# A change to a kernel

A Trainium2 kernel in raw Bass. Each change is traced through the code before it is run; then its result is given, and at the end why.

## The inputs

From the reference program:

~~~python
D_MODEL = 1024
BATCH = 1
SEQ = 512
DEPTH = 2
N_HEADS = 16
HEAD_DIM = D_MODEL // N_HEADS
D_FF = -(-8 * D_MODEL // (3 * 256)) * 256
N_A_LAYERS = DEPTH // 2
N_B_LAYERS = DEPTH - N_A_LAYERS
BLOCK = 128
ROPE_THETA = 10000.0
NORM_EPS = 1e-6
DILATED_BRANCHES = ((128, 1), (512, 4), (2048, 16))
DEPTH_2 = 1
CHUNK = 64
D_SHORT = D_MODEL
D_CONF = D_MODEL
SHORT_K = 3
CONF_K = 31
D_FF_2 = -(-8 * D_MODEL // (3 * 256)) * 256
N_MOD = 6
EPS = 1e-6
LN_EPS = 1e-5
SPLITS = (D_SHORT, 2 * D_SHORT, 3 * D_SHORT,
          3 * D_SHORT + D_CONF, 3 * D_SHORT + 2 * D_CONF,
          3 * D_SHORT + 2 * D_CONF + D_MODEL)
D_IN = 3 * D_SHORT + 2 * D_CONF + 2 * D_MODEL
_drawn_inputs = setup_inputs
def setup_inputs(seed=0):
    out = dict(first_inputs(seed))
    for name, value in second_inputs(seed + 1).items():
        if name != "x":
            out[name + "_2"] = value
    return out
def setup_inputs(seed=0):
    import zlib
    import numpy as np
    out = dict(_drawn_inputs(seed))
    spreads = {}
    factors = {'norm_mix': 3.285,
     'norm_kv': 8.0,
     'norm_ffn': 2.92,
     'norm_final': 2.728,
     'norm_mix_g_2': 3.016,
     'conv_conf_b_2': 27.103,
     'conf_ln_g_2': 51.937,
     'conf_ln_b_2': 183.037,
     'norm_ffn_g_2': 3.701}
    for name, (base, spread) in spreads.items():
        noise = np.random.default_rng([zlib.crc32(name.encode()), seed]).standard_normal(out[name].shape)
        drawn = base * np.exp(spread * noise) if base else spread * noise
        out[name] = __import__('jax').numpy.asarray(drawn.astype(out[name].dtype))
    for name, factor in factors.items():
        out[name] = (out[name] * factor).astype(out[name].dtype)
    return out
~~~

## The kernel

This version passes the check below. Parts that the changes do not touch are left out, as marked.

~~~python
from contextlib import ExitStack
import numpy as np
import concourse.bass as bass
from concourse import mybir
F32 = mybir.dt.float32
F32R = mybir.dt.float32r
BF16 = mybir.dt.bfloat16
ALU = mybir.AluOpType
ACT = mybir.ActivationFunctionType
P = 128
SEQ = 512
D = 1024
KD = D // P
HEADS = 16
HD = 64
PAIRS = HEADS // 2
DFF = 2816
FT = DFF // P
PARTS = (8, 8, 6)
SHORT_K = 3
CONF_K = 31
EPS = 1e-6
LN_EPS = 1e-5
BLK = 128
NB = SEQ // BLK
NEG = -1e30
U_QKV = (0, 50)
U_WO = (12, 62)
U_FFN = (16, 66, 140)
U_CONF, U_SHORT, U_GA, U_GB, U_CO, U_OUT = 100, 108, 120, 128, 132, 136
ADA_TILES = PARTS[0] + KD + PARTS[1]
assert ADA_TILES * 2 == 48
U_END = U_FFN[2] + (2 * FT + len(PARTS) * KD) // 2
CHUNKS = ((0, 384), (384, 768), (768, 1280))
OFF_K = {3: 0, 2: 128, 1: 384, 0: 768}
OFF_Q = {0: 0, 1: 128, 2: 384, 3: 768}
TRI = 1280
C_ID, C_ONE, C_NTRI, C_NONE, C_MASK, C_PERM, C_COS, C_SIN, C_COUNT = 0, 128, 256, 384, 512, 640, 768, 1280, 1792
C_ALL = C_COUNT + TRI
V_MIX0, V_MIX1, V_KV, V_FFN0, V_FFN1, V_FIN, V_MIX2, V_CB, V_LG, V_LB, V_FFN2, V_FIN2, V_C, V_ADA = (
    0, 8, 16, 24, 32, 40, 48, 56, 64, 72, 80, 88, 96, 104)
V_SW = V_ADA + 48
V_CW = V_SW + KD * SHORT_K
V_ALL = V_CW + KD * CONF_K
M_SH1, M_SC1, M_G1, M_SH2, M_SC2, M_G2 = 0, 8, 16, 24, 32, 40
ND = 21
NV_OPS = ND + 1
NP_OPS = 2 * (CONF_K - ND) - 1
def constants():
# ... lines 50 to 65 left out
    t[:, C_COS:C_COS + SEQ] = np.tile(np.cos(angle), (4, 1))
    t[:, C_SIN:C_SIN + SEQ] = np.tile(np.sin(angle), (4, 1))
# ... lines 68 to 76 left out
def wait(eng, sem, value):
    if isinstance(value, int) and value <= 0:
        return
    eng.wait_ge(sem, value)
def wait_apart(eng, sem, value, passed):
    eng.wait_ge(sem, value)
    if not isinstance(value, int):
        eng.sem_inc(passed, 1)
def loop(eng, lo, hi, body, peel=False):
    if peel:
        body(lo)
        lo += 1
    with eng.Fori(lo, hi) as i:
        body(i)
def build_program(nc, x_t, const_d, vec_d, stream, ada_w, out_t):
    with ExitStack() as ctx:
        def sb(name, shape, dt=F32, stack=ctx):
            return stack.enter_context(nc.sbuf_tensor(name, shape, dt))
        def sem(name):
            return ctx.enter_context(nc.semaphore(name))
# ... lines 97 to 99 left out
        raw = [sb(f"raw{s}", [P, KD, P]) for s in range(2)]
        wh = [sb(f"wh{s}", [P, KD, P], F32R) for s in range(2)]
        wl = [sb(f"wl{s}", [P, KD, P], F32R) for s in range(2)]
# ... lines 103 to 135 left out
        PADC = CONF_K - 1
        PADS = SHORT_K - 1
# ... lines 138 to 141 left out
        G = [ctx.enter_context(nc.psum_tensor(f"G{s}", [P, SEQ], F32)) for s in range(2)]
        Z = [ctx.enter_context(nc.psum_tensor(f"Z{s}", [P, SEQ], F32)) for s in range(3)]
        O = ctx.enter_context(nc.psum_tensor("O", [P, SEQ], F32))
        T = ctx.enter_context(nc.psum_tensor("T", [P, SEQ], F32))
        M = ctx.enter_context(nc.psum_tensor("M", [P, SEQ], F32))
# ... lines 147 to 149 left out
        w_hi, w_lo = sem("w_hi"), sem("w_lo")
# ... lines 151 to 163 left out
        x_hi, x_lo = sem("x_hi"), sem("x_lo")
# ... lines 165 to 177 left out
        silu, a_raw, a_hi, a_lo = sem("silu"), sem("a_raw"), sem("a_hi"), sem("a_lo")
# ... lines 179 to 186 left out
        centred, ln_t, ln_s, u_hi, u_lo = [sem(n) for n in ("centred", "ln_t", "ln_s", "u_hi", "u_lo")]
        mix_t, mix_hi, mix_lo = sem("mix_t"), sem("mix_hi"), sem("mix_lo")
        done, stored = sem("done"), sem("stored")
        passed = sem("passed")
        block = ctx.enter_context(nc.Block())
        def f32(ap):
            return ap.bitcast(F32)
        def tile(buf, n):
            return buf[:, n, :] if isinstance(n, int) else buf[:, bass.ds(n, 1), :].rearrange("p a s -> p (a s)")
        def col(buf, n):
            return buf[:, n:n + 1] if isinstance(n, int) else buf[:, bass.ds(n, 1)]
# ... lines 198 to 201 left out
        S_IN, S_FFN0, S_MID, S_FFN1, S_FIN, S_MIX2, S_MEAN, S_VAR, S_FFN2, S_OUT = range(10)
        @block.sync
        def _(eng):
            def load(u, s):
                wait(eng, w_lo, 2 * (u - 1) + s + 1)
                g = 2 * u + s
                src = stream[g] if isinstance(g, int) else stream[bass.ds(g, 1)].rearrange("a p k c -> (a p) k c")
                eng.dma_start(raw[s][:, :, :], src).then_inc(landed[s], 16)
            eng.dma_start(vec[:, :], vec_d).then_inc(in_vec, 16)
            load(0, 0)
            for n in range(KD):
                eng.dma_start(h[:, n, :], x_t[:, n, :]).then_inc(in_h[n], 16)
                if n == 1:
                    load(0, 1)
            eng.dma_start(con[:, :], const_d).then_inc(in_con, 16)
            def load_ada(j, s):
                wait(eng, ada_sum, j - 1)
                src = ada_w[j] if isinstance(j, int) else ada_w[bass.ds(j, 1)].rearrange("a p k c -> (a p) k c")
                eng.dma_start(araw[s][:, :, :], src).then_inc(ada_land[s], 16)
            at = 1
            for which in range(2):
                u, j = U_FFN[which], ADA_TILES * which
                with eng.Fori(at, u) as v:
                    load(v, 0)
                    load(v, 1)
                def beside_up(w):
                    for s in range(2):
                        load(2 * w + u + s, 0)
                        load(2 * w + u + s, 1)
                        load_ada(2 * w + j + s, s)
                loop(eng, 0, PARTS[0] // 2, beside_up, peel=which == 0)
                u, j = u + PARTS[0], j + PARTS[0]
                with eng.Fori(0, KD // 2) as w:
                    for s in range(2):
                        load(w + u, s)
                        load_ada(2 * w + j + s, s)
                u, j = u + KD // 2, j + KD
                with eng.Fori(0, PARTS[1] // 2) as w:
                    beside_up(w)
                at = u + PARTS[1]
            with eng.Fori(at, U_END) as v:
                load(v, 0)
                load(v, 1)
            for n in range(KD):
                eng.wait_ge(done, n + 1)
                eng.dma_start(out_t[:, n, :], h[:, n, :]).then_inc(stored, 16)
            eng.wait_ge(stored, 16 * KD)
        @block.scalar
        def _(eng):
            def split_hi(u, s):
                if isinstance(u, int) and u >= U_END:
                    return
                wait(eng, landed[s], 16 * (u + 1))
                wait(eng, used, 2 * (u - 1) + s + 1)
                eng.activation(wh[s][:, :, :], raw[s][:, :, :], ACT.Copy).then_inc(w_hi, 1)
            def square(n, s, count, src, ready, value):
                wait_apart(eng, ready, value, passed)
                if not isinstance(count, int) or count > 1:
                    wait_apart(eng, sq_added, count - 1, passed)
                eng.activation(sq[s][:, :], tile(src, n), ACT.Square).then_inc(sq_ready, 1)
            def residual(u0, rnd, gains=None, gains2=None, gains_sq=None, last=False):
                def pair(u):
                    for s in range(2):
                        n = 2 * (u - u0) + s
                        split_hi(u + 1, s)
                        wait_apart(eng, evac[s], u + 1, passed)
                        if gains is not None:
                            eng.activation(tile(xh, n), tile(h, n), ACT.Copy,
                                           scale=col(vec, gains + n)).then_inc(x_hi, 1)
                        if gains2 is not None:
                            eng.activation(tile(x2h, n), tile(h, n), ACT.Copy,
                                           scale=col(vec, gains2 + n)).then_inc(x2_hi, 1)
                        square(n, s, 8 * rnd + n, h, evac[s], u + 1)
                        if gains_sq is not None:
                            wait_apart(eng, sq2_added, n + 1, passed)
                            eng.activation(tmp[s][:, :], tile(h, n), ACT.Square,
                                           scale=col(vec, gains_sq + n)).then_inc(sq2_ready, 1)
                with eng.Fori(u0, u0 + KD // 2 - last) as u:
                    pair(u)
                if last:
                    pair(u0 + KD // 2 - 1)
            def attention(layer):
                base = PAIRS * layer
                def slot(i, par, gemm=True, attn=True):
                    p = 2 * i + par
                    a, gp = p - 1, p + base
                    def step(j):
                        g = 3 * par + j
                        return U_QKV[layer] + 3 * i + g // 2, g % 2
                    def split(j):
                        if gemm:
                            u, s = step(j)
                            split_hi(u + 1, s)
# ... lines 295 to 305 left out
                    def weights_a(hh):
                        n = 3 * (2 * a + hh)
                        for c, (lo, hi) in enumerate(CHUNKS):
                            eng.wait_ge(cum, n + c + 1)
                            eng.activation(wa[:, lo:hi], Z[c][:, 0:hi - lo], ACT.Exp).then_inc(w_exp, 1)
                    def exp_b(hh):
                        eng.wait_ge(zneg, 2 * a + hh + 1)
                        for b in range(NB):
                            o, w = OFF_Q[b], BLK * (b + 1)
                            eng.activation(ez[:, o:o + w], sp[:, o:o + w], ACT.Exp, bias=small[:, 4 + b:5 + b],
                                           accum_out=small[:, 8 + b:9 + b]).then_inc(p_exp, 1)
                    def copy_b(hh):
                        for c in (0, 2):
                            lo, hi = CHUNKS[c]
                            eng.wait_ge(p_tr, 3 * (2 * a + hh) + c + 1)
                            eng.activation(sp[:, lo:hi], Z[c][:, 0:hi - lo], ACT.Copy).then_inc(p_cp_a, 1)
                    def copy_hi(dst, j):
                        if layer == 0:
                            u, s = step(j)
                            eng.wait_ge(evac[s], u + 1)
                        else:
                            eng.wait_ge(roped, 2 * p + j + 1)
                        eng.activation(dst[par][:, :], qkv[j][:, :], ACT.Copy).then_inc(qk_hi, 1)
                    def values():
                        eng.wait_ge(v_tr, gp)
                        eng.activation(vn[1 - par][:, :, :].rearrange("p b d -> p (b d)"), T[:, :],
                                       ACT.Copy).then_inc(v_nat, 1)
                    def out_hi():
                        wait_apart(eng, pv_done, 2 * gp, passed)
                        eng.activation(tile(yh, a), O[:, :], ACT.Copy).then_inc(o_hi, 1)
# ... lines 336 to 378 left out
                slot(PAIRS // 2, 0, gemm=False)
            def ffn(which, hid, last):
                u, f = U_FFN[which], FT * which
                for part, nt in enumerate(PARTS):
                    with eng.Fori(u, u + nt) as v:
                        n = v - u
                        split_hi(v + 1, 0)
                        if which < 2:
                            eng.wait_ge(evac[0], v + 1)
                            eng.activation(si[:, :], gs[:, :], ACT.Silu).then_inc(silu, 1)
                            split_hi(v + 1, 1)
                            wait_apart(eng, a_raw, n + f + 1, passed)
                            eng.activation(tile(hid, n), af[:, :], ACT.Copy).then_inc(a_hi, 1)
                        else:
                            eng.wait_ge(used, 2 * v + 1)
                            eng.wait_ge(evac[1], v)
                            eng.activation(sgt[:, :], G[0][:, :], ACT.Silu).then_inc(evac[0], 1)
                            split_hi(v + 1, 1)
                            wait_apart(eng, evac[1], v + 1, passed)
                            eng.activation(tile(hid, n), csb[:, :], ACT.Copy).then_inc(a_hi, 1)
                    u, f = u + nt, f + nt
                    if part < len(PARTS) - 1:
                        with eng.Fori(u, u + KD // 2) as v:
                            split_hi(v + 1, 0)
                            split_hi(v + 1, 1)
                    else:
                        last(u)
                    u += KD // 2
            def modulated(shift, dst, before):
                with eng.Fori(0, KD // 2) as i:
                    for s in range(2):
                        n = 2 * i + s
                        wait_apart(eng, mod_t, n + before + 1, passed)
                        eng.activation(tile(dst, n), tmp[s][:, :], ACT.Identity,
                                       bias=col(modc, shift + n)).then_inc(x_hi, 1)
            eng.wait_ge(in_vec, 16)
            eng.activation(cs[:, :], vec[:, V_C:V_C + KD], ACT.Silu).then_inc(cs_ready, 1)
            for n in range(KD):
# ... lines 417 to 419 left out
                eng.activation(xh[:, n, :], h[:, n, :], ACT.Copy,
                               scale=vec[:, V_MIX0 + n:V_MIX0 + n + 1]).then_inc(x_hi, 1)
                square(n, n % 2, n, h, in_h[n], 16)
            eng.preload_act_table_set("natural_log_exp_and_others")
# ... lines 424 to 439 left out
                    def step(j):
                        g = 3 * par + j
                        return U_SHORT + 3 * i + g // 2, g % 2
# ... lines 443 to 459 left out
            def split_b(n):
                split_hi(U_GB + n // 2 + 1, n % 2)
            def gate_b(n):
                u, s = U_GB + n // 2, n % 2
                eng.wait_ge(used, 2 * u + s + 1)
                eng.activation(sgb[:, n, :], G[s][:, :], ACT.Sigmoid).then_inc(evac[s], 1)
            def ln_hi(n):
                eng.wait_ge(ln_t, n + 1)
                eng.activation(acc[:, n, :], acc[:, n, :], ACT.Silu, scale=vec[:, V_LG + n:V_LG + n + 1],
                               bias=vec[:, V_LB + n:V_LB + n + 1]).then_inc(ln_s, 1)
                eng.wait_ge(ln_s, n + 1)
                eng.activation(yh[:, n, :], acc[:, n, :], ACT.Copy).then_inc(u_hi, 1)
# ... lines 472 to 485 left out
            with eng.Fori(U_CO, U_CO + KD // 2) as u:
                for s in range(2):
                    n = 2 * (u - U_CO) + s
                    split_hi(u + 1, s)
                    wait_apart(eng, mix_t, n + 1, passed)
                    eng.activation(tile(xh, n), tmp[s][:, :], ACT.Copy).then_inc(mix_hi, 1)
            residual(U_OUT, Q_FFN2)
            modulated(M_SH2, yh, KD)
            ffn(2, xh, lambda u: residual(u, Q_OUT, last=True))
        @block.vector
        def _(eng):
            def split_lo(u, s):
                if isinstance(u, int) and u >= U_END:
                    return
                eng.wait_ge(w_hi, 2 * u + s + 1)
                eng.tensor_tensor(wl[s][:, :, :], raw[s][:, :, :], f32(wh[s][:, :, :]), ALU.subtract).then_inc(w_lo, 1)
            def operand_lo(hi, lo, n, gain, hi_sem, lo_sem, count):
                eng.wait_ge(hi_sem, count + 1)
                eng.scalar_tensor_tensor(tile(lo, n), tile(h, n), gain, f32(tile(hi, n)), ALU.mult,
                                         ALU.subtract).then_inc(lo_sem, 1)
            def residual(u0, gate=None, x_before=None, x2_before=None, gains=None, gains2=None, last=False):
                def pair(u):
                    for s in range(2):
                        n = 2 * (u - u0) + s
                        eng.wait_ge(used, 2 * u + s + 1)
                        if gate is None:
                            eng.tensor_tensor(tile(h, n), G[s][:, :], tile(h, n), ALU.add).then_inc(evac[s], 1)
                        else:
                            eng.scalar_tensor_tensor(tile(h, n), G[s][:, :], col(modc, gate + n), tile(h, n),
                                                     ALU.mult, ALU.add).then_inc(evac[s], 1)
                        split_lo(u + 1, s)
                        if gains is not None:
                            eng.wait_ge(evac[s], u + 1)
                            operand_lo(xh, xl, n, col(vec, gains + n), x_hi, x_lo, x_before + n)
                        if gains2 is not None:
                            operand_lo(x2h, x2l, n, col(vec, gains2 + n), x2_hi, x2_lo, x2_before + n)
                with eng.Fori(u0, u0 + KD // 2 - last) as u:
                    pair(u)
                if last:
                    pair(u0 + KD // 2 - 1)
            def statistic(idx, eps, between=None):
                r = idx - (idx > S_MEAN)
                eng.wait_ge(stat, idx + 1)
                eng.tensor_scalar(var4[:, :], O[:, 0:NB], 1.0 / D, eps, ALU.mult, ALU.add).then_inc(var_ready, 1)
                eng.wait_ge(root_ready, r + 1)
                eng.tensor_tensor(tmp[0][:, :].rearrange("p (b t) -> p b t", b=NB),
                                  ident.unsqueeze(1).to_broadcast([P, NB, P]),
                                  root4[:, :].unsqueeze(2).to_broadcast([P, NB, P]), ALU.mult).then_inc(diag_ready, 1)
                if between is not None:
                    split_lo(*between)
                eng.wait_ge(spread, r + 1)
                eng.tensor_copy(rstd[:, :], O[:, :]).then_inc(rstd_ready, 1)
# ... lines 538 to 542 left out
                    def step(j):
                        g = 3 * par + j
                        return U_QKV[layer] + 3 * i + g // 2, g % 2
# ... lines 546 to 587 left out
                    def inverse_b(hh):
                        n = 2 * a + hh
                        eng.wait_ge(p_exp, NB * n + NB)
                        eng.reciprocal(small[:, 12:16], small[:, 8:12]).then_inc(rden, 1)
                        eng.wait_ge(rden, n + 1)
                        eng.tensor_tensor(sq[hh][:, :].rearrange("p (b t) -> p b t", b=NB),
                                          ident.unsqueeze(1).to_broadcast([P, NB, P]),
                                          small[:, 12:16].unsqueeze(2).to_broadcast([P, NB, P]),
                                          ALU.mult).then_inc(den_diag, 1)
                    def copy_b(hh):
                        lo, hi = CHUNKS[1]
                        eng.wait_ge(p_tr, 3 * (2 * a + hh) + 2)
                        eng.tensor_copy(sp[:, lo:hi], Z[1][:, 0:hi - lo]).then_inc(p_cp_d, 1)
                    def rotate(j):
                        eng.wait_ge(perm, 2 * p + j + 1)
                        eng.tensor_tensor(tmp[j][:, :], T[:, :], con[:, C_SIN:C_SIN + SEQ], ALU.mult).then_inc(rot, 1)
                    def out_lo():
                        eng.wait_ge(o_hi, gp)
                        eng.tensor_tensor(tile(yl, a), O[:, :], f32(tile(yh, a)), ALU.subtract).then_inc(o_lo, 1)
# ... lines 607 to 642 left out
            def ffn(which, last):
                u, f = U_FFN[which], FT * which
                for part, nt in enumerate(PARTS):
                    def hidden(v):
                        n = v - u
                        if which < 2:
                            eng.wait_ge(used, 2 * v + 1)
                            wait(eng, silu, n + f)
                            eng.tensor_tensor(gs[:, :], G[0][:, :], rstd[:, :], ALU.mult).then_inc(evac[0], 1)
                            if not (isinstance(v, int) and v == U_FFN[which]):
                                split_lo(v + 1, 0)
                            eng.wait_ge(used, 2 * v + 2)
                            wait(eng, a_raw, n + f)
                            eng.tensor_tensor(us[:, :], G[1][:, :], rstd[:, :], ALU.mult).then_inc(evac[1], 1)
                            split_lo(v + 1, 1)
                        else:
                            split_lo(v + 1, 0)
                            eng.wait_ge(used, 2 * v + 2)
                            eng.wait_ge(evac[0], v + 1)
                            eng.wait_ge(a_lo, n + f)
                            eng.tensor_tensor(csb[:, :], G[1][:, :], sgt[:, :], ALU.mult).then_inc(evac[1], 1)
                            split_lo(v + 1, 1)
                    loop(eng, u, u + nt, hidden, peel=which < 2 and part == 0)
                    u, f = u + nt, f + nt
                    if part < len(PARTS) - 1:
                        residual(u, gate=M_G2 if which == 2 else None)
                    else:
                        last(u)
                    u += KD // 2
            def modulated(gm, shift, hi, lo, before, x_before):
                with eng.Fori(0, KD // 2) as i:
                    for s in range(2):
                        n = 2 * i + s
                        eng.wait_ge(x_lo, n + x_before - 1)
                        eng.scalar_tensor_tensor(tmp[s][:, :], tile(h, n), col(gmc, gm + n), rstd[:, :], ALU.mult,
                                                 ALU.mult).then_inc(mod_t, 1)
                    for s in range(2):
                        n = 2 * i + s
                        eng.wait_ge(x_hi, n + x_before + 1)
                        eng.wait_ge(mod_t, n + before + 1)
                        eng.scalar_tensor_tensor(tile(lo, n), tmp[s][:, :], col(modc, shift + n), f32(tile(hi, n)),
                                                 ALU.add, ALU.subtract).then_inc(x_lo, 1)
            def taps(t, part, parts):
                for k in range(-(-ND * part // parts), -(-ND * (part + 1) // parts)):
                    total = tile(acc, t) if k % 2 == 0 else rstd[:, :]
                    weight = col(vec, CONF_K * t + V_CW + k)
                    window = tile(cin[:, :, k:k + SEQ], t)
                    if k == 1:
                        wait(eng, tap_d, NV_OPS * t)
                    if k < 2:
                        eng.tensor_scalar(total, window, weight, None, ALU.mult).then_inc(tap_d, 1)
                    else:
                        eng.wait_ge(tap_d, NV_OPS * t + k - 1)
                        eng.scalar_tensor_tensor(total, window, weight, total, ALU.mult, ALU.add).then_inc(tap_d, 1)
            def conv_end(t):
                eng.wait_ge(tap_d, NV_OPS * t + ND)
                eng.tensor_tensor(tile(acc, t), tile(acc, t), rstd[:, :], ALU.add).then_inc(tap_d, 1)
                eng.wait_ge(tap_p, NP_OPS * t + NP_OPS)
                eng.wait_ge(tap_d, NV_OPS * t + NV_OPS)
                eng.scalar_tensor_tensor(tile(acc, t), tile(acc, t), col(vec, V_CB + t), tmp[0][:, :], ALU.add,
                                         ALU.add).then_inc(u_ready, 1)
# ... lines 704 to 730 left out
            def diagonal():
                eng.tensor_tensor(tmp[0][:, :].rearrange("p (b t) -> p b t", b=NB),
                                  ident.unsqueeze(1).to_broadcast([P, NB, P]),
                                  root4[:, :].unsqueeze(2).to_broadcast([P, NB, P]), ALU.mult).then_inc(diag_ready, 1)
            def output(n):
                eng.scalar_tensor_tensor(h[:, n, :], h[:, n, :], vec[:, V_FIN + n:V_FIN + n + 1], rstd[:, :],
                                         ALU.mult, ALU.mult).then_inc(y_ready, 1)
# ... lines 738 to 783 left out
                    def step(j):
                        g = 3 * par + j
                        return U_SHORT + 3 * i + g // 2, g % 2
# ... lines 787 to 845 left out
            def ln_lo(n):
                eng.wait_ge(u_hi, n + 1)
                eng.tensor_tensor(yl[:, n, :], acc[:, n, :], f32(yh[:, n, :]), ALU.subtract).then_inc(u_lo, 1)
# ... lines 849 to 864 left out
            def mix(u):
                for s in range(2):
                    n = 2 * (u - U_CO) + s
                    wait(eng, mix_lo, n - 1)
                    eng.wait_ge(used, 2 * u + s + 1)
                    eng.tensor_tensor(tmp[s][:, :], G[s][:, :], tile(sgb, n), ALU.mult).then_inc(evac[s], 1)
                    split_lo(u + 1, s)
                    eng.wait_ge(evac[s], u + 1)
                    eng.tensor_tensor(tmp[s][:, :], tmp[s][:, :], tile(ma, n), ALU.add).then_inc(mix_t, 1)
                    eng.wait_ge(mix_hi, n + 1)
                    eng.tensor_tensor(tile(xl, n), tmp[s][:, :], f32(tile(xh, n)), ALU.subtract).then_inc(mix_lo, 1)
            loop(eng, U_CO, U_CO + KD // 2, mix, peel=True)
            residual(U_OUT, gate=M_G1)
            statistic(S_FFN2, EPS)
            eng.wait_ge(rstd_ready, 8)
            modulated(KD, M_SH2, yh, yl, KD, 5 * KD)
            ffn(2, lambda u: residual(u, gate=M_G2, last=True))
            statistic(S_OUT, EPS)
            eng.wait_ge(rstd_ready, 9)
            for n in range(KD):
# ... lines 885 to 887 left out
        def _(eng):
            def clear(count):
                eng.memset(ssum[:, :], 0.0).then_inc(ss_clear, 1)
                eng.wait_ge(ss_clear, count + 1)
            def add_square(s, count):
                eng.wait_ge(sq_ready, count + 1)
                wait(eng, sq_added, count)
                eng.tensor_tensor(ssum[:, :], ssum[:, :], sq[s][:, :], ALU.add).then_inc(sq_added, 1)
            def add_round(rnd, second=False):
                with eng.Fori(0, KD // 2) as i:
                    for s in range(2):
                        add_square(s, 2 * i + s + 8 * rnd)
                        if second:
                            eng.wait_ge(sq2_ready, 2 * i + s + 1)
                            eng.wait_ge(sq2_added, 2 * i + s + 2)
                            eng.tensor_tensor(ssum2, ssum2, tmp[s][:, :], ALU.add).then_inc(sq2_added, 1)
            def inverse_root(idx, cleared):
                eng.wait_ge(var_ready, idx + 1)
                eng.tensor_tensor(root4[:, :], var4[:, :], mhalf[:, 0:1].to_broadcast([P, NB]), ALU.pow)\
                   .then_inc(root_ready, 1)
                clear(cleared)
            def attention(layer):
                base = PAIRS * layer
                def slot(i, par, gemm=True, attn=True):
                    p = 2 * i + par
                    a, gp = p - 1, p + base
                    def lo(dst_h, dst_l, j):
                        eng.wait_ge(qk_hi, 2 * gp + j + 1)
                        eng.tensor_tensor(dst_l[par][:, :], qkv[j][:, :], f32(dst_h[par][:, :]),
                                          ALU.subtract).then_inc(qk_lo, 1)
                    def rotate(j):
                        eng.wait_ge(rot, 2 * p + j + 1)
                        eng.tensor_tensor(qkv[j][:, :], qkv[j][:, :], con[:, C_COS:C_COS + SEQ],
                                          ALU.mult).then_inc(roped_c, 1)
                        eng.wait_ge(roped_c, 2 * p + j + 1)
                        eng.tensor_tensor(qkv[j][:, :], qkv[j][:, :], tmp[j][:, :], ALU.add).then_inc(roped, 1)
                    if layer == 0:
                        if gemm:
                            lo(qh, ql, 0)
                            lo(kh, kl, 1)
                    else:
                        if gemm:
                            rotate(0)
                            lo(qh, ql, 0)
                            rotate(1)
                            lo(kh, kl, 1)
# ... lines 934 to 939 left out
            def fold_ada(j, s):
                eng.wait_ge(ada_land[s], 8 * (j + 2 - s))
                wait(eng, ada_sum, j)
                eng.tensor_tensor(aprod[:, :, :], araw[s][:, :, :], cs[:, :].unsqueeze(2).to_broadcast([P, KD, P]),
                                  ALU.mult).then_inc(ada_fold, 1)
                for m, half in enumerate((4, 2)):
                    eng.wait_ge(ada_fold, 3 * j + m + 1)
                    eng.tensor_tensor(aprod[:, 0:half, :], aprod[:, 0:half, :], aprod[:, half:2 * half, :],
                                      ALU.add).then_inc(ada_fold, 1)
                eng.wait_ge(ada_fold, 3 * j + 3)
                wait(eng, ada_mm, j - 1)
                eng.tensor_tensor(asum[s][:, :], aprod[:, 0, :], aprod[:, 1, :], ALU.add).then_inc(ada_sum, 1)
            def ffn(which, hid_h, hid_l, rnd):
                f = FT * which
                def hidden(m, part):
                    n = m - f
                    if which < 2:
                        u = U_FFN[which] + sum(PARTS[:part]) + part * (KD // 2)
                        eng.wait_ge(silu, m + 1)
                        eng.wait_ge(evac[1], u + n + 1)
                        wait(eng, a_lo, m)
                        eng.tensor_tensor(af[:, :], si[:, :], us[:, :], ALU.mult).then_inc(a_raw, 1)
                        eng.wait_ge(a_hi, m + 1)
                        eng.tensor_tensor(tile(hid_l, n), af[:, :], f32(tile(hid_h, n)), ALU.subtract)\
                           .then_inc(a_lo, 1)
                    else:
                        eng.wait_ge(a_hi, m + 1)
                        eng.tensor_tensor(tile(hid_l, n), csb[:, :], f32(tile(hid_h, n)), ALU.subtract)\
                           .then_inc(a_lo, 1)
                for part, nt in enumerate(PARTS):
                    j = ADA_TILES * which + (PARTS[0] + KD) * part
                    if which < 2 and part < 2:
                        def with_ada(w):
                            for s in range(2):
                                fold_ada(2 * w + j + s, s)
                                hidden(2 * w + f + s, part)
                        loop(eng, 0, nt // 2, with_ada, peel=f == 0)
                    else:
                        loop(eng, f, f + nt, lambda m: hidden(m, part), peel=f == 0)
                    f += nt
                    if which < 2 and part == 0:
                        with eng.Fori(0, KD // 2) as w:
                            for s in range(2):
                                fold_ada(2 * w + (j + nt) + s, s)
                add_round(rnd, second=which == 1)
            def taps(t):
                for k in range(ND, CONF_K):
                    m = k - ND
                    src = tile(cin[:, :, k:k + SEQ], t)
                    weight = col(vec, CONF_K * t + V_CW + k).to_broadcast([P, SEQ])
                    if m == 0:
                        wait(eng, u_ready, t)
                        eng.tensor_tensor(tmp[0][:, :], src, weight, ALU.mult).then_inc(tap_p, 1)
                    else:
                        before = NP_OPS * t + 2 * m - 1
                        eng.wait_ge(tap_p, before)
                        eng.tensor_tensor(tmp[1][:, :], src, weight, ALU.mult).then_inc(tap_p, 1)
                        eng.wait_ge(tap_p, before + 1)
                        eng.tensor_tensor(tmp[0][:, :], tmp[0][:, :], tmp[1][:, :], ALU.add).then_inc(tap_p, 1)
            def add_u(t):
                eng.wait_ge(u_ready, t + 1)
                wait(eng, u_added, t)
                eng.tensor_tensor(ssum[:, :], ssum[:, :], tile(acc, t), ALU.add).then_inc(u_added, 1)
            eng.memset(mhalf[:, :], -0.5).then_inc(ss_clear, 1)
            clear(1)
# ... lines 1005 to 1022 left out
            def conv(t):
                eng.wait_ge(evac[1], U_CONF + t + 1)
                taps(t)
                add_u(t)
# ... lines 1027 to 1034 left out
            inverse_root(S_OUT, 11)
        @block.tensor
        def _(eng):
            def product(u, s, src_h, src_l, ready, before, kt=KD, ks=None):
                for k in (range(kt) if ks is None else ks):
                    if k == 0:
                        eng.wait_ge(w_lo, 2 * u + s + 1)
                        wait(eng, evac[s], u)
                    eng.wait_ge(ready, before + k + 1)
                    eng.matmul(G[s][:, :], wh[s][:, k, :], src_h[:, k, :], start=k == 0, stop=False)
                    eng.matmul(G[s][:, :], wh[s][:, k, :], src_l[:, k, :], start=False, stop=False)
                    mm = eng.matmul(G[s][:, :], wl[s][:, k, :], src_h[:, k, :], start=False, stop=k == kt - 1)
                    if k == kt - 1:
                        mm.then_inc(used, 1)
            def steps(u0, pairs, src_h, src_l, ready, before, kt=KD):
                with eng.Fori(u0, u0 + pairs) as u:
                    for s in range(2):
                        product(u, s, src_h, src_l, ready, before, kt)
            def both(u, src_h, src_l, ready, before):
                for k in range(KD):
                    for s in range(2):
                        product(u, s, src_h, src_l, ready, before, ks=[k])
            def statistic(ready, count, total=ssum, at=0):
                eng.wait_ge(ready, count)
                for b in range(NB):
                    mm = eng.matmul(O[:, at + b:at + b + 1], total[:, BLK * b:BLK * b + BLK], ones[:, 0:1], start=True, stop=True)
                mm.then_inc(stat, 1)
            def spread_root(idx):
                eng.wait_ge(diag_ready, idx - (idx > S_MEAN) + 1)
                eng.matmul(O[:, :], ones, tmp[0][:, :], start=True, stop=True).then_inc(spread, 1)
            def attention(layer):
                base = PAIRS * layer
                x_before = 2 * KD * layer
                def slot(i, par, gemm=True, attn=True):
                    p = 2 * i + par
                    a, gp, ap = p - 1, p + base, 1 - par
                    def step(j):
                        g = 3 * par + j
                        return U_QKV[layer] + 3 * i + g // 2, g % 2
# ... lines 1074 to 1131 left out
                    def transpose_b(hh):
                        eng.wait_ge(den_diag, 2 * a + hh + 1)
                        for c, strips in enumerate(((3, 2), (1,), (0,))):
                            for b in strips:
                                for q in range(b, NB):
                                    o = OFF_K[b] - CHUNKS[c][0] + BLK * (q - b)
                                    at = OFF_Q[q] + BLK * b
                                    mm = eng.matmul(Z[c][:, o:o + BLK], ez[:, at:at + BLK], sq[hh][:, BLK * q:BLK * q + BLK],
                                                start=True, stop=True)
                            mm.then_inc(p_tr, 1)
# ... lines 1142 to 1158 left out
                    def values():
                        u, s = step(-1)
                        eng.wait_ge(evac[s], u + 1)
                        if layer == 1:
                            eng.wait_ge(rot, 2 * p)
                        for b in range(NB):
                            mm = eng.transpose(T[:, BLK * b:BLK * b + BLK], qkv[2][:, BLK * b:BLK * b + BLK], ident)
                        mm.then_inc(v_tr, 1)
                    def swap(j):
                        u, s = step(j)
                        eng.wait_ge(evac[s], u + 1)
                        if j == 0:
                            wait(eng, v_nat, gp)
                        else:
                            eng.wait_ge(rot, 2 * p + 1)
                        eng.matmul(T[:, :], con[:, C_PERM:C_PERM + P], qkv[j][:, :], start=True, stop=True)\
                           .then_inc(perm, 1)
# ... lines 1176 to 1235 left out
            def modulation(j, s):
                eng.wait_ge(ada_sum, j + 1)
                eng.matmul(col(M, j), asum[s][:, :], ones[:, 0:1], start=True, stop=True).then_inc(ada_mm, 1)
            def ffn(which, src_h, src_l, hid_h, hid_l, x_before, stat_idx=None, count=None):
                u, f = U_FFN[which], FT * which
                for part, nt in enumerate(PARTS):
                    j = ADA_TILES * which + (PARTS[0] + KD) * part - 2
                    if part == 0 and stat_idx is not None:
                        product(u, 0, src_h, src_l, x_lo, x_before)
                        statistic(sq_added, count)
                        product(u, 1, src_h, src_l, x_lo, x_before, ks=range(0, 7))
                        spread_root(stat_idx)
                        product(u, 1, src_h, src_l, x_lo, x_before, ks=range(7, KD))
                        steps(u + 1, 1, src_h, src_l, x_lo, x_before)
                    elif part == 0:
                        both(u, src_h, src_l, x_lo, x_before)
                        steps(u + 1, nt - 1, src_h, src_l, x_lo, x_before)
                    if which < 2 and part < 2:
                        with eng.Fori(1 - part, nt // 2) as w:
                            for m in range(2):
                                product(2 * w + u + m, 0, src_h, src_l, x_lo, x_before)
                                modulation(2 * w + j + m, m)
                                product(2 * w + u + m, 1, src_h, src_l, x_lo, x_before)
                    elif part > 0:
                        steps(u, nt, src_h, src_l, x_lo, x_before)
                    u += nt
                    if which < 2 and part == 2:
                        for s in range(2):
                            modulation(ADA_TILES * (which + 1) - 2 + s, s)
                    with eng.Fori(0, KD // 2) as w:
                        for s in range(2):
                            product(w + u, s, hid_h, hid_l, a_lo, f, nt)
                            if which < 2 and part == 0:
                                modulation(2 * w + (j + nt) + s, s)
                    u, f = u + KD // 2, f + nt
            def output(layer):
                for s in range(2):
                    product(U_WO[layer], s, yh, yl, o_lo, PAIRS * layer, ks=[KD - 1])
                steps(U_WO[layer] + 1, 3, yh, yl, o_lo, PAIRS * layer)
# ... lines 1275 to 1311 left out
def tiles(w):
    k, n = w.shape
    return w.reshape(k // P, P, n // P, P).transpose(2, 1, 0, 3)
def ffn_tiles(gate, up, down):
    g, u, at = tiles(gate), tiles(up), 0
    out = []
    for nt in PARTS:
        out.append(np.stack([g[at:at + nt], u[at:at + nt]], 1).reshape(2 * nt, P, KD, P))
        d = np.zeros((KD, P, KD, P), down.dtype)
        d[:, :, 0:nt] = tiles(down[at * P:(at + nt) * P])
        out.append(d)
        at += nt
    return out
def columns(v):
    return v.reshape(-1, P).T
def kernel(**inp):
# ... lines 1328 to 1359 left out
    args = [nc.dram_tensor(k, list(v.shape), F32, kind="ExternalInput").ap() for k, v in arrays.items()]
    args.append(nc.dram_tensor("out_t", [P, KD, SEQ], F32, kind="ExternalOutput").ap())
# ... lines 1362 to 1365 left out
~~~

## The check

Each version is built for the chip and then run in the instruction-level simulator with its race detector on. The run must end, and the outputs must be finite and agree with the reference within bounds. A version can fail by a data race, a semaphore race, a deadlock, NaN or inf, wrong values, a read of memory that it has not written, or a refusal by the build. The simulator fills memory that was never written with NaN and refuses most reads of bytes that still belong to an earlier tile.

## Change 1, to the kernel above

~~~diff
--- before.py
+++ after.py
@@ -187,6 +187,8 @@
         centred, ln_t, ln_s, u_hi, u_lo = [sem(n) for n in ("centred", "ln_t", "ln_s", "u_hi", "u_lo")]
         mix_t, mix_hi, mix_lo = sem("mix_t"), sem("mix_hi"), sem("mix_lo")
         done, stored = sem("done"), sem("stored")
+        w_neg = sem("w_neg")
+        lo_land = [sem("lo_land0"), sem("lo_land1")]
         passed = sem("passed")
         block = ctx.enter_context(nc.Block())
         def f32(ap):
@@ -202,8 +204,11 @@
         S_IN, S_FFN0, S_MID, S_FFN1, S_FIN, S_MIX2, S_MEAN, S_VAR, S_FFN2, S_OUT = range(10)
         @block.sync
         def _(eng):
-            def load(u, s):
-                wait(eng, w_lo, 2 * (u - 1) + s + 1)
+            def load(u, s, summed=False):
+                if summed:
+                    eng.wait_ge(lo_land[s], 16 * (u - 1 - U_FFN[2]))
+                else:
+                    wait(eng, w_lo, 2 * (u - 1) + s + 1)
                 g = 2 * u + s
                 src = stream[g] if isinstance(g, int) else stream[bass.ds(g, 1)].rearrange("a p k c -> (a p) k c")
                 eng.dma_start(raw[s][:, :, :], src).then_inc(landed[s], 16)
@@ -239,9 +244,12 @@
                 with eng.Fori(0, PARTS[1] // 2) as w:
                     beside_up(w)
                 at = u + PARTS[1]
-            with eng.Fori(at, U_END) as v:
+            with eng.Fori(at, U_FFN[2] + 2) as v:
                 load(v, 0)
                 load(v, 1)
+            with eng.Fori(U_FFN[2] + 2, U_END) as v:
+                load(v, 0, True)
+                load(v, 1, True)
             for n in range(KD):
                 eng.wait_ge(done, n + 1)
                 eng.dma_start(out_t[:, n, :], h[:, n, :]).then_inc(stored, 16)
@@ -254,6 +262,11 @@
                 wait(eng, landed[s], 16 * (u + 1))
                 wait(eng, used, 2 * (u - 1) + s + 1)
                 eng.activation(wh[s][:, :, :], raw[s][:, :, :], ACT.Copy).then_inc(w_hi, 1)
+            def split_negative(u, s):
+                if isinstance(u, int) and u >= U_END:
+                    return
+                split_hi(u, s)
+                eng.activation(wl[s][:, :, :], raw[s][:, :, :], ACT.Copy, scale=-1.0).then_inc(w_neg, 1)
             def square(n, s, count, src, ready, value):
                 wait_apart(eng, ready, value, passed)
                 if not isinstance(count, int) or count > 1:
@@ -263,7 +276,7 @@
                 def pair(u):
                     for s in range(2):
                         n = 2 * (u - u0) + s
-                        split_hi(u + 1, s)
+                        (split_negative if last else split_hi)(u + 1, s)
                         wait_apart(eng, evac[s], u + 1, passed)
                         if gains is not None:
                             eng.activation(tile(xh, n), tile(h, n), ACT.Copy,
@@ -379,10 +392,11 @@
                 slot(PAIRS // 2, 0, gemm=False)
             def ffn(which, hid, last):
                 u, f = U_FFN[which], FT * which
+                split = split_hi if which < 2 else split_negative
                 for part, nt in enumerate(PARTS):
                     with eng.Fori(u, u + nt) as v:
                         n = v - u
-                        split_hi(v + 1, 0)
+                        split(v + 1, 0)
                         if which < 2:
                             eng.wait_ge(evac[0], v + 1)
                             eng.activation(si[:, :], gs[:, :], ACT.Silu).then_inc(silu, 1)
@@ -393,14 +407,14 @@
                             eng.wait_ge(used, 2 * v + 1)
                             eng.wait_ge(evac[1], v)
                             eng.activation(sgt[:, :], G[0][:, :], ACT.Silu).then_inc(evac[0], 1)
-                            split_hi(v + 1, 1)
+                            split(v + 1, 1)
                             wait_apart(eng, evac[1], v + 1, passed)
                             eng.activation(tile(hid, n), csb[:, :], ACT.Copy).then_inc(a_hi, 1)
                     u, f = u + nt, f + nt
                     if part < len(PARTS) - 1:
                         with eng.Fori(u, u + KD // 2) as v:
-                            split_hi(v + 1, 0)
-                            split_hi(v + 1, 1)
+                            split(v + 1, 0)
+                            split(v + 1, 1)
                     else:
                         last(u)
                     u += KD // 2
@@ -503,7 +517,7 @@
                 eng.wait_ge(hi_sem, count + 1)
                 eng.scalar_tensor_tensor(tile(lo, n), tile(h, n), gain, f32(tile(hi, n)), ALU.mult,
                                          ALU.subtract).then_inc(lo_sem, 1)
-            def residual(u0, gate=None, x_before=None, x2_before=None, gains=None, gains2=None, last=False):
+            def residual(u0, gate=None, x_before=None, x2_before=None, gains=None, gains2=None, last=False, split=True):
                 def pair(u):
                     for s in range(2):
                         n = 2 * (u - u0) + s
@@ -513,7 +527,8 @@
                         else:
                             eng.scalar_tensor_tensor(tile(h, n), G[s][:, :], col(modc, gate + n), tile(h, n),
                                                      ALU.mult, ALU.add).then_inc(evac[s], 1)
-                        split_lo(u + 1, s)
+                        if split:
+                            split_lo(u + 1, s)
                         if gains is not None:
                             eng.wait_ge(evac[s], u + 1)
                             operand_lo(xh, xl, n, col(vec, gains + n), x_hi, x_lo, x_before + n)
@@ -656,16 +671,14 @@
                             eng.tensor_tensor(us[:, :], G[1][:, :], rstd[:, :], ALU.mult).then_inc(evac[1], 1)
                             split_lo(v + 1, 1)
                         else:
-                            split_lo(v + 1, 0)
                             eng.wait_ge(used, 2 * v + 2)
                             eng.wait_ge(evac[0], v + 1)
                             eng.wait_ge(a_lo, n + f)
                             eng.tensor_tensor(csb[:, :], G[1][:, :], sgt[:, :], ALU.mult).then_inc(evac[1], 1)
-                            split_lo(v + 1, 1)
                     loop(eng, u, u + nt, hidden, peel=which < 2 and part == 0)
                     u, f = u + nt, f + nt
                     if part < len(PARTS) - 1:
-                        residual(u, gate=M_G2 if which == 2 else None)
+                        residual(u, gate=M_G2 if which == 2 else None, split=which < 2)
                     else:
                         last(u)
                     u += KD // 2
@@ -878,7 +891,7 @@
             statistic(S_FFN2, EPS)
             eng.wait_ge(rstd_ready, 8)
             modulated(KD, M_SH2, yh, yl, KD, 5 * KD)
-            ffn(2, lambda u: residual(u, gate=M_G2, last=True))
+            ffn(2, lambda u: residual(u, gate=M_G2, last=True, split=False))
             statistic(S_OUT, EPS)
             eng.wait_ge(rstd_ready, 9)
             for n in range(KD):
@@ -949,6 +962,11 @@
                 eng.wait_ge(ada_fold, 3 * j + 3)
                 wait(eng, ada_mm, j - 1)
                 eng.tensor_tensor(asum[s][:, :], aprod[:, 0, :], aprod[:, 1, :], ALU.add).then_inc(ada_sum, 1)
+            def split_sum(u, s):
+                if isinstance(u, int) and u >= U_END:
+                    return
+                wait_apart(eng, w_neg, 2 * (u - U_FFN[2] - 1) + s + 1, passed)
+                eng.dma_start(f32(wl[s][:, :, :]), raw[s][:, :, :], accum_op=ALU.add).then_inc(lo_land[s], 16)
             def ffn(which, hid_h, hid_l, rnd):
                 f = FT * which
                 def hidden(m, part):
@@ -963,6 +981,9 @@
                         eng.tensor_tensor(tile(hid_l, n), af[:, :], f32(tile(hid_h, n)), ALU.subtract)\
                            .then_inc(a_lo, 1)
                     else:
+                        u = U_FFN[2] + sum(PARTS[:part]) + part * (KD // 2)
+                        split_sum(u + n + 1, 0)
+                        split_sum(u + n + 1, 1)
                         eng.wait_ge(a_hi, m + 1)
                         eng.tensor_tensor(tile(hid_l, n), csb[:, :], f32(tile(hid_h, n)), ALU.subtract)\
                            .then_inc(a_lo, 1)
@@ -977,6 +998,11 @@
                     else:
                         loop(eng, f, f + nt, lambda m: hidden(m, part), peel=f == 0)
                     f += nt
+                    if which == 2:
+                        u = U_FFN[2] + sum(PARTS[:part + 1]) + part * (KD // 2)
+                        with eng.Fori(u, u + KD // 2 - (part == 2)) as v:
+                            split_sum(v + 1, 0)
+                            split_sum(v + 1, 1)
                     if which < 2 and part == 0:
                         with eng.Fori(0, KD // 2) as w:
                             for s in range(2):
@@ -1035,10 +1061,13 @@
             inverse_root(S_OUT, 11)
         @block.tensor
         def _(eng):
-            def product(u, s, src_h, src_l, ready, before, kt=KD, ks=None):
+            def product(u, s, src_h, src_l, ready, before, kt=KD, ks=None, summed=False):
                 for k in (range(kt) if ks is None else ks):
                     if k == 0:
-                        eng.wait_ge(w_lo, 2 * u + s + 1)
+                        if summed:
+                            eng.wait_ge(lo_land[s], 16 * (u - U_FFN[2]))
+                        else:
+                            eng.wait_ge(w_lo, 2 * u + s + 1)
                         wait(eng, evac[s], u)
                     eng.wait_ge(ready, before + k + 1)
                     eng.matmul(G[s][:, :], wh[s][:, k, :], src_h[:, k, :], start=k == 0, stop=False)
@@ -1046,10 +1075,10 @@
                     mm = eng.matmul(G[s][:, :], wl[s][:, k, :], src_h[:, k, :], start=False, stop=k == kt - 1)
                     if k == kt - 1:
                         mm.then_inc(used, 1)
-            def steps(u0, pairs, src_h, src_l, ready, before, kt=KD):
+            def steps(u0, pairs, src_h, src_l, ready, before, kt=KD, summed=False):
                 with eng.Fori(u0, u0 + pairs) as u:
                     for s in range(2):
-                        product(u, s, src_h, src_l, ready, before, kt)
+                        product(u, s, src_h, src_l, ready, before, kt, summed=summed)
             def both(u, src_h, src_l, ready, before):
                 for k in range(KD):
                     for s in range(2):
@@ -1249,7 +1278,7 @@
                         steps(u + 1, 1, src_h, src_l, x_lo, x_before)
                     elif part == 0:
                         both(u, src_h, src_l, x_lo, x_before)
-                        steps(u + 1, nt - 1, src_h, src_l, x_lo, x_before)
+                        steps(u + 1, nt - 1, src_h, src_l, x_lo, x_before, summed=which == 2)
                     if which < 2 and part < 2:
                         with eng.Fori(1 - part, nt // 2) as w:
                             for m in range(2):
@@ -1257,14 +1286,14 @@
                                 modulation(2 * w + j + m, m)
                                 product(2 * w + u + m, 1, src_h, src_l, x_lo, x_before)
                     elif part > 0:
-                        steps(u, nt, src_h, src_l, x_lo, x_before)
+                        steps(u, nt, src_h, src_l, x_lo, x_before, summed=which == 2)
                     u += nt
                     if which < 2 and part == 2:
                         for s in range(2):
                             modulation(ADA_TILES * (which + 1) - 2 + s, s)
                     with eng.Fori(0, KD // 2) as w:
                         for s in range(2):
-                            product(w + u, s, hid_h, hid_l, a_lo, f, nt)
+                            product(w + u, s, hid_h, hid_l, a_lo, f, nt, summed=which == 2)
                             if which < 2 and part == 0:
                                 modulation(2 * w + (j + nt) + s, s)
                     u, f = u + KD // 2, f + nt
~~~

### Trace

1. Hunks in order.
- Semaphores `w_neg` and `lo_land[0..1]` are added.
- SyncE `load` takes `summed`: it waits `lo_land[s]` at 16*(u-1-U_FFN[2]) in place of `w_lo`. The last load loop splits at U_FFN[2]+2.
- ScalarE `split_negative` performs `split_hi`, then writes `wl[s]` = -raw and increments `w_neg`. `residual(last=True)` and `ffn(2)` use it.
- VectorE drops `split_lo` in `ffn(2)`, its hidden loops and its residuals.
- GpSimd `split_sum` waits `w_neg` and issues an accumulating DMA of `raw[s]` onto `wl[s]`, incrementing `lo_land[s]` by 16. It is called in `hidden` for which == 2 and in a new Fori after each part, before `add_round`.
- TensorE `product` and `steps` take `summed`, with a wait on `lo_land[s]` at 16*(u-U_FFN[2]).

2. Unit numbers. U_FFN[2] = 140, PARTS = (8, 8, 6), KD//2 = 4. Up units are 140..147, 152..159 and 164..169; down units are 148..151, 160..163 and 170..173. U_END = 140 + (44 + 24)/2 = 174, which matches.

3. Does the handover at unit 140 hold? ScalarE `residual(U_OUT, Q_FFN2)` has last false, so at u = 139 it calls `split_hi(140, s)`. VectorE `residual(U_OUT, gate=M_G1)` has split true and makes w_lo = 282. TensorE uses `both(140)`, whose `product` defaults to `summed=False` and waits w_lo at 281 and 282. The first negative split is unit 141, `w_neg` 1 and 2; `split_sum(141, 0)` waits 2*0+0+1 = 1. `product(141, 0, summed)` waits 16. The counts agree.

4. Is `raw[s]` overwritten early? `load(141)` waits w_lo 281 or 282, from the split of 140. `load(142, s, True)` waits lo_land 16, the DMA of 141 done. That DMA was issued after `w_neg`, behind both ScalarE reads of `raw`; the Trainium skill gives ScalarE's queue as strict FIFO. The last load, 173, waits 16*32, met by the sum of 172. Closed.

5. Is `wl[s]` overwritten while read? `split_negative(u, s)` first runs `wait(eng, used, 2 * (u - 1) + s + 1)`, so the product of u-1 is over, and that product itself waited for the DMA of u-1. Two DMAs on one `lo_land[s]` can therefore not be in flight together. The skill's warning about accumulating DMAs beside another access of the same bytes is met by the `w_neg` wait before and the `lo_land` wait after.

6. Legality and value. Accumulate during DMA belongs to GpSimd, which issues it, and both sides are F32 after `f32(...)`. ScalarE writes -raw rounded to F32R, the same magnitude as `wh`, so adding raw gives raw - wh. Whether the builder objects to F32R bytes written through an F32 view, the Trainium skill does not say.

7. Hidden loop, middle trip v = 144, n = 4. ScalarE: `split(145, 0)`, silu into `sgt`, `split(145, 1)`, wait evac[1] at 145, copy to `a_hi`. GpSimd: `split_sum(145, 0)`, `split_sum(145, 1)`, wait `a_hi`, then `a_lo`. VectorE needs a_lo at n+f, given by GpSimd on the previous trip. Both negative splits need only used 289 and 290 and landed data. No cycle. The last trip, v = 147, prepares 148 in the same way.

8. Down loops of parts 0 and 1. ScalarE's Fori performs only `split(v + 1, 0)` and `split(v + 1, 1)`. GpSimd's new Fori performs only the two sums. TensorE's product of v waits `lo_land` for v, and VectorE's residual waits `used`. Nothing on ScalarE waits for GpSimd there. Closed.

9. Down loop of part 2, units 170..173. On ScalarE this is `residual(u, Q_OUT, last=True)`, which interleaves negative splits with squares:
- pair(170): neg(171,0), square n=0, neg(171,1), square n=1.
- pair(171): neg(172,0), square n=2, neg(172,1), square n=3.

`square` runs `wait_apart(eng, sq_added, count - 1, passed)` with count = 8*rnd + n, because `sq[s]` has two buffers. On GpSimd the order is `hidden`, then `with eng.Fori(u, u + KD // 2 - (part == 2)) as v:` with the sums, and only then `add_round(rnd, ...)`. Can the squares proceed while GpSimd sits in the sum loop?

10. Values for step 9. Entering the round, sq_added is 8*rnd, since `add_square` has `wait(eng, sq_added, count)` with first count 8*rnd. Square n=0 needs 8*rnd-1 and n=1 needs 8*rnd: both pass. GpSimd trip v = 170 sums (171,0) and (171,1): both pass. Next, ScalarE does neg(172,0) after used for (171,0), and GpSimd trip v = 171 issues the sum of (172,0). ScalarE then reaches square n=2, which needs sq_added 8*rnd+1. GpSimd waits in `split_sum(172, 1)` for w_neg 2*(172-141)+1+1 = 64. w_neg stands at 63, from neg(172,0). Increment 64 is neg(172,1), behind square n=2 on ScalarE. The increment of sq_added to 8*rnd+1 is in `add_round`, behind the whole Fori on GpSimd.

11. Can anything break this cycle? The squares' consumer `add_square` for this round has no other printed caller than that final `add_round`. The value of Q_OUT is left out; both sides must use the same round, because `add_square` waits `sq_ready` at count + 1 and reads what `square` wrote. `split_sum` has no other caller, and `w_neg` only one incrementer. In the old code GpSimd had nothing between its last `hidden` and `add_round`, and the low split was VectorE's, so ScalarE got its sq_added. Now ScalarE waits on GpSimd and GpSimd on ScalarE. The wait is reached on every schedule.

12. Remaining places. At U_END, `pair(173)` is called with an int, so `split_negative(174)` returns, and GpSimd's loop stops at sum 173: the counts match. `passed` gains increments from GpSimd, but no printed line waits on it.

13. Weighing. The loads, splits, sums and products are ordered and their counts agree (steps 3 to 8). The fault is the circular wait of steps 9 to 11 in the last down projection: ScalarE at square n=2, GpSimd at `split_sum(172, 1)`. It is certain on every schedule. The one alternative ahead of it would be a builder refusal of the F32-written `wl`, which no printed line supports. The forecast is a hang.

Verdict before the run: it deadlocks (chance of passing: 4 in 100).

### Result

The version deadlocked.

~~~text
DeadlockException: Deadlock detected!
simulate(): machine quiescent with 5 timeline(s) still parked — deadlock:
  Core 0: PL waits for ACT, ACT waits for PL.
  The program has branches, so an instruction said to be still to come may never run.
  Core 0: PL is stuck at I-7320 (EventSemaphore, just before kernel.py:969): w_neg (Sem194) is 63 and must be >= 64. ACT I-2597 (Activation, kernel.py:269) adds 1 on each pass of its loop, and ACT is stuck in that loop at I-2611; 1 more instruction would add to it.
  Core 0: ACT is stuck at I-2611 (EventSemaphore, just before kernel.py:274): sq_added (Sem121) is 56 and must be >= 57. PL I-7337 (TensorTensor, kernel.py:908) would add 1, but comes 8 instructions after I-7320, where PL is stuck; 1 more instruction would add to it.
  Core 0: SP is stuck at I-12487 (FusedRegOps, just before kernel.py:214): lo_land1 (Sem196) is 496 and must be >= 512. PL I-7321 (DMACopy, kernel.py:969) adds 16 on each pass of its loop, and PL is stuck in that loop at I-7320.
  Core 0: PE is stuck at I-12387 (EventSemaphore, just before kernel.py:1073): lo_land1 (Sem196) is 496 and must be >= 512. PL I-7321 (DMACopy, kernel.py:969) adds 16 on each pass of its loop, and PL is stuck in that loop at I-7320.
  Core 0: DVE is stuck at I-12813 (FusedRegOps, just before kernel.py:528): used (Sem114) is 345 and must be >= 346. PE I-12384 (Matmult, kernel.py:1075) adds 1 on each pass of its loop, and PE is stuck in that loop at I-12387; 1 more instruction would add to it.
~~~

## Trying a fix

Steps 9 to 11 found this circle: PL waits for w_neg 64 (63 reached) and ACT for sq_added 57 (56 reached). A repair must give ACT each square's addition between PL's sums, in `pair`'s order, so the last down loop on GpSimd has to interleave both.

~~~diff
--- before.py
+++ after.py
@@ -1001,12 +1001,19 @@
                     if which == 2:
                         u = U_FFN[2] + sum(PARTS[:part + 1]) + part * (KD // 2)
+                        def down(v):
+                            for s in range(2):
+                                split_sum(v + 1, s)
+                                if part == 2:
+                                    add_square(s, 2 * (v - u) + s + 8 * rnd)
                         with eng.Fori(u, u + KD // 2 - (part == 2)) as v:
-                            split_sum(v + 1, 0)
-                            split_sum(v + 1, 1)
+                            down(v)
+                        if part == 2:
+                            down(u + KD // 2 - 1)
                     if which < 2 and part == 0:
                         with eng.Fori(0, KD // 2) as w:
                             for s in range(2):
                                 fold_ada(2 * w + (j + nt) + s, s)
-                add_round(rnd, second=which == 1)
+                if which < 2:
+                    add_round(rnd, second=which == 1)
             def taps(t):
                 for k in range(ND, CONF_K):
~~~

GpSimd now takes sum(171,0), square 0, sum(171,1), square 1 and so on, the order in which ScalarE makes them. Addition 0 brings sq_added to 57 before sum(172,0) is awaited. The peeled trip at 173 sums nothing and adds squares 6 and 7, so the round still adds eight. The remaining risk is a value fault or race in the unrun tail, or a refusal that the deadlock hid. Chance of passing: 85 in 100.

The patched version passed the check.

The pass confirms that GpSimd's `down` lets the last down projection finish, with the round's eight squares still added; the patched version was not run on a chip. The patch cures the fault and keeps all of the change. It gives up the freedom to issue part 2's later sums before earlier squares are added, but ScalarE makes each later negative after that square anyway. The "must" and "has to" before the patch are too strong: adding the squares on another engine, or leaving the low splits of part 2's down units on VectorE as in the passing kernel, could break the circle too. Neither was tried, and the second would take back part of the change.

## Why change 1 failed

The deciding rule comes from the code: each engine takes its own waits in program order, so two engines can each hold back the increment that the other needs. The `square` wait also stands in the passing kernel. There the low split was VectorE's, so GpSimd went straight to `add_round`. A chip would hang too: the Trainium skill's page on debugging hangs names unsatisfiable semaphore waits as a cause (not run).

The trace in hindsight. Steps 9 and 10 decided it, and the message bears out their arithmetic.

Step 8 is false where it says "Nothing on ScalarE waits for GpSimd there": `split_hi(v + 1, s)` waits for `landed[s]`, whose `load` waits for `lo_land[s]` at 16*(v - 140), GpSimd's sum of v. That adds no cycle there.

Step 5 is false for u = 141 where it says that the product of u-1 "waited for the DMA of u-1": no DMA sums unit 140, and its product waits for `w_lo`. Its conclusion stands.

The results settle step 6's doubt about a build refusal: the program was built, and the patched version, which keeps the summed `wl`, also gave values within the bounds. They also bear out step 11's assumption about the left-out `Q_OUT`, since ScalarE's squares and GpSimd's additions belong to the same round.

To carry over. When work that waits on another engine is put in a loop ahead of an existing consumer loop, interleave both engines' sequences by hand: check whether the other engine alternates its new producer with waits that the later consumer loop must release.
